# A change to a kernel

A Trainium2 kernel in raw Bass. Each change is traced through the code before it is run; then its result is given, and at the end why.

## The inputs

From the reference program:

~~~python
D_MODEL = 1024
BATCH = 1
SEQ = 512
DEPTH = 1
CHUNK = 64
Q_BLOCK = 128
N_HEADS = 8
QK_NOPE_DIM = 64
QK_ROPE_DIM = 32
V_HEAD_DIM = 64
Q_LORA_RANK = 512
KV_LORA_RANK = 256
MLA_WIDTH = N_HEADS * V_HEAD_DIM
ROPE_THETA = 10000.0
POOL_WINDOWS = (2, 4, 8, 16)
N_POOL_GROUPS = len(POOL_WINDOWS)
POOL_WIDTH = D_MODEL // 2
POOL_GROUP_DIM = POOL_WIDTH // N_POOL_GROUPS
MIX_WIDTH = MLA_WIDTH + POOL_WIDTH
IN_COLS = Q_LORA_RANK + KV_LORA_RANK + QK_ROPE_DIM + POOL_WIDTH
D_FF = 2816
LN_EPS = 1e-5
RMS_EPS = 1e-6
N_SUBLAYERS = 3
ALPHA = (2.0 * DEPTH) ** 0.25
BETA = (8.0 * DEPTH) ** -0.25
kernel_name = "hybrid_mla_multiscale_pool_macaron_deepnorm_adaln"
_drawn_inputs = setup_inputs
def setup_inputs(seed: int = 0) -> dict:
    key = jax.random.key(seed)
    ks = jax.random.split(key, 24)
    f32 = jnp.float32
    def nrm(k, shape, scale):
        return jax.random.normal(k, shape, f32) * scale
    x = jax.random.normal(ks[0], (BATCH, SEQ, D_MODEL), f32)
    c = jax.random.normal(ks[1], (BATCH, D_MODEL), f32)
    offsets = jax.random.randint(ks[2], (BATCH, 1), 0, 1024, dtype=jnp.int32)
    positions = offsets + jnp.arange(SEQ, dtype=jnp.int32)[None, :]
    return {
        'x': x,
        'c': c,
        'positions': positions,
        'ln_in_g': 1.0 + nrm(ks[3], (D_MODEL,), 0.02),
        'ln_in_b': nrm(ks[4], (D_MODEL,), 0.02),
        'w_ada': nrm(ks[5], (DEPTH, D_MODEL, N_SUBLAYERS * 3 * D_MODEL), 0.5 * D_MODEL ** -0.5),
        'b_ada': nrm(ks[6], (DEPTH, N_SUBLAYERS * 3 * D_MODEL), 0.02),
        'ffn1_w_in': nrm(ks[7], (DEPTH, D_MODEL, 2 * D_FF), D_MODEL ** -0.5),
        'ffn1_w_out': nrm(ks[8], (DEPTH, D_FF, D_MODEL), BETA * D_FF ** -0.5),
        'w_in': nrm(ks[9], (DEPTH, D_MODEL, IN_COLS), D_MODEL ** -0.5),
        'q_norm_g': 1.0 + nrm(ks[10], (DEPTH, Q_LORA_RANK), 0.02),
        'kv_norm_g': 1.0 + nrm(ks[11], (DEPTH, KV_LORA_RANK), 0.02),
        'w_uq': nrm(ks[12], (DEPTH, Q_LORA_RANK, N_HEADS * (QK_NOPE_DIM + QK_ROPE_DIM)), Q_LORA_RANK ** -0.5),
        'w_ukv': nrm(ks[13], (DEPTH, KV_LORA_RANK, N_HEADS * (QK_NOPE_DIM + V_HEAD_DIM)), KV_LORA_RANK ** -0.5),
        'pool_w': nrm(ks[14], (DEPTH, N_POOL_GROUPS, POOL_GROUP_DIM, POOL_GROUP_DIM), POOL_GROUP_DIM ** -0.5),
        'pool_b': nrm(ks[15], (DEPTH, N_POOL_GROUPS, POOL_GROUP_DIM), 0.02),
        'pool_scale': 1.0 + nrm(ks[16], (DEPTH, POOL_WIDTH), 0.02),
        'w_out': nrm(ks[17], (DEPTH, MIX_WIDTH, D_MODEL), BETA * MIX_WIDTH ** -0.5),
        'ffn2_w_in': nrm(ks[18], (DEPTH, D_MODEL, 2 * D_FF), D_MODEL ** -0.5),
        'ffn2_w_out': nrm(ks[19], (DEPTH, D_FF, D_MODEL), BETA * D_FF ** -0.5),
        'post_ln_g': 1.0 + nrm(ks[20], (DEPTH, N_SUBLAYERS, D_MODEL), 0.02),
        'post_ln_b': nrm(ks[21], (DEPTH, N_SUBLAYERS, D_MODEL), 0.02),
    }
def setup_inputs(seed=0):
    import zlib
    import numpy as np
    out = dict(_drawn_inputs(seed))
    spreads = {}
    factors = {'ln_in_g': 3.003,
     'ln_in_b': 2.864,
     'b_ada': 5.94,
     'q_norm_g': 8.0,
     'kv_norm_g': 8.0,
     'w_uq': 5.049,
     'pool_b': 8.0,
     'pool_scale': 8.0}
    for name, (base, spread) in spreads.items():
        noise = np.random.default_rng([zlib.crc32(name.encode()), seed]).standard_normal(out[name].shape)
        drawn = base * np.exp(spread * noise) if base else spread * noise
        out[name] = __import__('jax').numpy.asarray(drawn.astype(out[name].dtype))
    for name, factor in factors.items():
        out[name] = (out[name] * factor).astype(out[name].dtype)
    return out
~~~

## The kernel

This version passes the check below. Parts that the changes do not touch are left out, as marked.

~~~python
import math
from contextlib import ExitStack
import numpy as np
import concourse.bass as bass
from concourse import mybir
P = 128
TOK = 512
D = 1024
KD = D // P
D_FF = 2816
FT = D_FF // P
HEADS, NOPE, ROPE, VDIM = 8, 64, 32, 64
QR, KVR = 512, 256
KQ, KKV = QR // P, KVR // P
WINDOWS = (2, 4, 8, 16)
NPG = len(WINDOWS)
PADW = 16
CHUNK = 64
QB = TOK // P
ALPHA = 2.0 ** 0.25
LN_EPS, RMS_EPS = 1e-5, 1e-6
# ... lines 22 to 27 stand in the diff
DOWN = DPM * KD
N_PROJ = 2 + 1 + KQ + NPG
MIX = N_PROJ + 1 + 1 + HEADS // 2 + KD
F1 = 0
F1_DOWN = F1 + UP
MX = F1_DOWN + DOWN
U_KNOPE = MX + N_PROJ
U_V = U_KNOPE + 1
U_UQ = U_V + 1
U_OUT = U_UQ + HEADS // 2
F2 = MX + MIX
# ... lines 39 to 63 stand in the diff
C_QG = C_BADA + 9 * KD
C_KVG = C_QG + KQ
C_PB = C_KVG + KKV
C_PS = C_PB + NPG
C_FREQ = C_PS + NPG
C_SIGN = C_FREQ + 1
C_RCNT = C_SIGN + 1
C_ID = C_RCNT + PADW
# ... lines 72 to 77 stand in the diff
    out = []
    for b in bits:
# ... lines 80 to 97 left out
def unit_width(n):
    for down, end in ((F1_DOWN, MX), (F2_DOWN, UNITS)):
# ... lines 100 to 111 stand in the diff
    ADD, SUB, MUL = ALU.add, ALU.subtract, ALU.mult
    with ExitStack() as ctx:
        def sb(name, shape, dt=F32, where=ctx):
# ... lines 115 to 126 stand in the diff
        sq = sb("sq", [P, 2, TOK])
        var = sb("var", [P, TOK])
        y0 = sb("y0", [P, TOK])
# ... lines 130 to 153 stand in the diff
        ffn_ctx = ExitStack()
        a_hi1 = sb("a_hi1", [P, FT, TOK], F32R, ffn_ctx)
        a_lo1 = sb("a_lo1", [P, FT, TOK], F32R, ffn_ctx)
        c_act = sb("c_act", [P, D], F32, ffn_ctx)
        ada_ring = sb("ada_ring", [P, 2, D], F32, ffn_ctx)
        ffn_ctx.close()
        mix_ctx = ExitStack()
# ... lines 161 to 166 left out
        u = sb("u", [P, NPG, PADW + TOK], F32, mix_ctx)
        wsum = sb("wsum", [P, 2, PADW + TOK], F32, mix_ctx)
        Q = sb("Q", [P, HEADS, TOK], F32, mix_ctx)
        K = sb("K", [P, HEADS, TOK], F32, mix_ctx)
# ... lines 171 to 176 stand in the diff
        a_lo2 = sb("a_lo2", [P, FT, TOK], F32R, ffn_ctx)
        ffn_ctx.close()
# ... lines 179 to 184 left out
        bank = [ctx.enter_context(nc.psum_tensor(f"bank{b}", [P, TOK], F32)) for b in range(8)]
        Y0, MEAN, SQR = 4, 6, 7
# ... lines 187 to 190 left out
        s_raw = [sem(f"raw_loaded{i}") for i in range(SLOTS)]
        s_ada = [sem(f"ada_loaded{i}") for i in range(2)]
        s_adadone = sem("ada_tiles_done")
        s_cact = sem("c_act_ready")
        s_ones, s_pad = sem("ones_ready"), sem("pad_ready")
        s_hi, s_lo = sem("w_hi_done"), sem("w_lo_done")
        s_used = sem("units_used")
        s_col = sem("derived_columns")
        s_out = sem("out_stored")
        s_e = [sem(f"e_done{p}") for p in range(4)]
# ... lines 201 to 213 left out
        s_silu = [sem(f"silu_done{f}") for f in range(2)]
        s_prod = [sem(f"product_done{f}") for f in range(2)]
        s_ah = [sem(f"a_hi_done{f}") for f in range(2)]
        s_al = [sem(f"a_lo_done{f}") for f in range(2)]
# ... lines 218 to 229 left out
        s_ph, s_pl = sem("pool_hi"), sem("pool_lo")
# ... lines 231 to 233 left out
        s_pv, s_mh, s_ml = sem("pv_done"), sem("attn_hi"), sem("attn_lo")
# ... lines 235 to 237 left out
        T_Q = T_V + QB
# ... lines 239 to 247 left out
        def group_ready(eng, t):
# ... lines 249 to 252 left out
            elif t < T_PL:
                hd = t - T_Q
# ... lines 255 to 266 left out
        def _(sp):
            for i in range(2):
                sp.dma_start(x[:, 4 * i:4 * i + 4, :],
# ... lines 270 to 329 stand in the diff
            sp.wait_ge(s_out, 16 * KD)
        @block.tensor
        def _(pe):
            mm = nc.tensor.matmul
            def mm3(out, lhs, rhs, first, last):
                (lh, ll), (rh, rl) = lhs, rhs
                mm(out, lh, rh, start=first, stop=False)
                mm(out, lh, rl, start=False, stop=False)
                return mm(out, ll, rh, start=False, stop=last)
            def w(slot, col):
                return w_hi[:, slot, col:col + P], w_lo[:, slot, col:col + P]
            def h(k):
                return h_hi[:, k, :], h_lo[:, k, :]
            def first_units(base, p):
                for j in range(3):
                    pe.wait_ge(s_lo, base + j + 1)
# ... lines 346 to 370 stand in the diff
            def stats_begin(p):
                pe.wait_ge(s_acc[p], 2 * (KD - 2))
                mm(bank[MEAN][:], ones_d[:], s_sum[:], start=True, stop=False)
                mm(bank[SQR][:], ones_d[:], q_sum[:], start=True, stop=False)
            def stats_end(p):
                pe.wait_ge(s_e[p], KD)
                mm(bank[MEAN][:], ones_d[:], x[:, KD - 1, :], start=False, stop=True).then_inc(s_st[p], 1)
# ... lines 378 to 425 stand in the diff
            pe.wait_ge(s_cc[0], 1)
            for m in range(KD):
                pe.wait_ge(s_e[0], m + 1)
# ... lines 429 to 434 left out
            for t in range(3, N_PROJ):
# ... lines 436 to 442 left out
                if t == 7:
                    pe.wait_ge(s_msum, KQ)
                    mm(bank[SQR][:], ones_t[:], q_sum[:], start=True, stop=True).then_inc(s_mst, 1)
            pe.wait_ge(s_lo, U_KNOPE + 1)
            pe.wait_ge(s_ll, KKV)
            for j in range(HEADS // 2):
# ... lines 449 to 455 stand in the diff
            for j in range(QB):
# ... lines 457 to 463 stand in the diff
                               k == 0, k == KKV - 1)
                last.then_inc(s_used if j == QB - 1 else s_grp, 1)
            for hd in range(HEADS):
                t = T_Q + hd
                pe.wait_ge(s_lo, U_UQ + hd // 2 + 1)
# ... lines 469 to 475 stand in the diff
            for g in range(NPG):
# ... lines 477 to 483 left out
            for step, k, _, kt, hv, _ in attn_steps():
                if k is not None:
                    hd, i = divmod(k, QB)
# ... lines 487 to 491 left out
                if kt is not None:
                    hd, i = divmod(kt, QB)
# ... lines 494 to 499 left out
                    for j in range(i + 1):
                        last = nc.tensor.transpose(out[:, j * P:(j + 1) * P],
                                                   prob[:, kt % 3, j * P:(j + 1) * P], ident)
                    last.then_inc(s_t, 1)
                if hv is not None:
                    pe.wait_ge(s_te, QB * (hv + 1))
                    if hv >= 4:
                        pe.wait_ge(s_ml, hv - 3)
                    r0 = VDIM * (hv % 2)
                    for j in range(QB):
                        last = mm(bank[hv // 2 % 2][r0:r0 + VDIM, j * P:],
                                  V[:, j, hv * VDIM:(hv + 1) * VDIM], PT[hv % 2][:, j, j * P:],
# ... lines 512 to 533 stand in the diff
            def root(p, mean_at):
                act.wait_ge(s_st[p], mean_at)
                fn(tmp[:], bank[MEAN][:], ACT.Square).then_inc(s_rq[p], 1)
                act.wait_ge(s_rv[p], 1)
                fn(y0[:], var[:], ACT.Ln).then_inc(s_rq[p], 1)
# ... lines 539 to 547 left out
            def square(p, m):
                if m == 0:
                    return
                if m == 1:
                    act.wait_ge(s_xs[p], 1)
                    fn(q_sum[:], x[:, 0, :], ACT.Square).then_inc(s_sq[p], 1)
                act.wait_ge(s_e[p], m + 1)
# ... lines 555 to 587 stand in the diff
            act.wait_ge(s_c, 16)
            fn(c_act[:], c_act[:], ACT.Silu).then_inc(s_cact, 1)
            preload(0, ACT.Ln)
            for m in range(KD):
                act.wait_ge(s_e[0], m + 1)
                if m >= 2:
# ... lines 594 to 611 stand in the diff
                act.wait_ge(s_ma, 2 * which + 1)
# ... lines 613 to 619 stand in the diff
            act.wait_ge(s_msum, 1)
            latent(5, cq[:, 2, :], sq[:, 0, :])
            for j in range(KKV):
                act.wait_ge(s_full, j + 1)
# ... lines 624 to 642 stand in the diff
            act.wait_ge(s_cols, 16)
            fn(rope_t[64:96, :], rope_t[64:96, :], ACT.Sin, scale=-1.0,
               bias=halfpi[64:96, :]).then_inc(s_ropet, 1)
            fn(rope_t[96:128, :], r1[96:128, :], ACT.Sin,
               scale=cols[96:128, C_SIGN:C_SIGN + 1]).then_inc(s_ropet, 1)
            for j in range(QB):
                t = T_V + j
                if j == 0:
# ... lines 651 to 657 stand in the diff
                t = T_Q + hd
# ... lines 659 to 665 stand in the diff
            for step, k, _, kt, _, hm in attn_steps():
                if k is not None:
                    i = k % QB
# ... lines 669 to 673 left out
                if kt is not None:
                    hd, i = divmod(kt, QB)
# ... lines 676 to 678 left out
                    fn(PT[hd % 2][:, 0:i + 1, i * P:(i + 1) * P],
                       bank[7 if kt % 2 == 0 else 3][:, 0:(i + 1) * P]
                       .rearrange("p (j n) -> p j n", n=P), ACT.Copy).then_inc(s_te, 1)
                if hm is not None:
                    act.wait_ge(s_pv, hm + 1)
                    r0 = VDIM * (hm % 2)
# ... lines 685 to 699 stand in the diff
                fn(x[:, m, :], x[:, m, :], ACT.Identity, scale=cols[:, C_LNG + 3 * KD + m:C_LNG + 3 * KD + m + 1],
                   bias=cols[:, C_LNB + 3 * KD + m:C_LNB + 3 * KD + m + 1]).then_inc(s_hh[3], 1)
        @block.vector
        def _(dve):
            tt, ts, stt, cp = (nc.vector.tensor_tensor, nc.vector.tensor_scalar,
                               nc.vector.scalar_tensor_tensor, nc.vector.tensor_copy)
            junk_start, junk_ring = act_t[:, 0, :].bitcast(BF16), var[:].bitcast(BF16)
            def ada(slot_ap, loaded, t, prev_done, junk=junk_ring):
# ... lines 708 to 722 stand in the diff
                ncol[0] += 1
# ... lines 724 to 775 left out
            def residual(p, m, ready_at):
                if m == 0:
                    dve.wait_ge(s_res[p - 1], KD)
                dve.wait_ge(s_used, ready_at)
# ... lines 780 to 782 left out
                if m >= 1:
# ... lines 784 to 809 stand in the diff
                    derive_in(1)
# ... lines 811 to 825 stand in the diff
                residual(p, KD - 1, base + UP + DPM * KD)
                root(p, 2)
                normalise(p, h_too=p < 3)
# ... lines 829 to 836 left out
            for t in range(ADA_FIRST // 2):
                ada(ada_first[:, t, :], (s_ada1[t // 4], 16), t, t if t else None,
                    junk_start)
            root(0, KD)
# ... lines 841 to 848 stand in the diff
            col(ts(qg[:], cols[:, C_QG:C_QG + KQ], SM_SCALE, None, MUL))
            for m in range(KD):
# ... lines 851 to 857 stand in the diff
                ts(var[:], src, scale, RMS_EPS, MUL, ADD).then_inc(s_mv, 1)
                dve.wait_ge(s_ma, 2 * which + 2)
                tt(tmp[:], y0[:], y0[:], MUL).then_inc(s_mv, 1)
                dve.wait_ge(s_mv, b + 2)
                stt(tmp[:], tmp[:], -0.5, var[:], MUL, MUL).then_inc(s_mv, 1)
# ... lines 863 to 888 left out
            def rope_high_parts():
# ... lines 890 to 894 left out
                rp(stt(r3, k2, PI22_PARTS[1], r3, MUL, ADD))
            def rope_sum():
                rp(tt(r1, r1, r2, ADD))
# ... lines 898 to 904 stand in the diff
            dve.wait_ge(s_pos, 16)
            cp(kr[64:128, :], bank[2][64:128, :]).then_inc(s_evd, 1)
            lo_after(MX + 2)
# ... lines 908 to 964 left out
            for step, k, kn, _, _, hm in attn_steps():
# ... lines 966 to 973 left out
                if kn is not None:
# ... lines 975 to 979 left out
                    ts(pr, pr, pinv[:, kn:kn + 1], None, MUL).then_inc(s_p, 1)
                if hm is not None:
                    dve.wait_ge(s_mh, hm + 1)
                    r0 = VDIM * (hm % 2)
# ... lines 984 to 995 stand in the diff
            tt, ts = nc.gpsimd.tensor_tensor, nc.gpsimd.tensor_scalar
            def h_split(p):
                for m in range(KD):
                    pool.wait_ge(s_hh[p], m + 1)
                    tt(h_lo[:, m, :], act_t[:, m % 2, :], h_hi[:, m, :].bitcast(F32), SUB)\
                        .then_inc(s_hl[p], 1)
# ... lines 1002 to 1017 stand in the diff
                for m in range(KD):
                    tt(x[:, m, :], x[:, m, :], shift[:], SUB).then_inc(s_xs[p], 1)
                for m in range(1, KD - 1):
                    pool.wait_ge(s_e[p], m + 1)
                    if m == 1:
                        pool.wait_ge(s_xs[p], 1)
                        tt(s_sum[:], x[:, 0, :], x[:, 1, :], ADD).then_inc(s_acc[p], 1)
                    else:
                        pool.wait_ge(s_acc[p], 2 * m - 2)
                        tt(s_sum[:], s_sum[:], x[:, m, :], ADD).then_inc(s_acc[p], 1)
# ... lines 1028 to 1035 stand in the diff
            nc.gpsimd.memset(halfpi[:], math.pi / 2).then_inc(s_ones, 1)
            h_split(0)
            ffn(0, 1, a_hi1, a_lo1)
# ... lines 1039 to 1058 left out
            def windows(g):
                pool.wait_ge(s_pad, 1)
                pool.wait_ge(s_evd, 2 + g)
                src, end = u[:, g, :], PADW + TOK
                for d in range(g + 1):
                    s, dst = 1 << d, wsum[:, d % 2, :]
                    win(tt(dst[:, 2 * s - 1:end], src[:, 2 * s - 1:end], src[:, s - 1:end - s], ADD))
                    src = dst
# ... lines 1067 to 1088 left out
def kernel(**inputs):
# ... lines 1090 to 1095 left out
    units = np.zeros((UNITS, P, UNIT), np.float32)
    for base, w_in, w_out in ((F1, "ffn1_w_in", "ffn1_w_out"), (F2, "ffn2_w_in", "ffn2_w_out")):
# ... lines 1098 to 1110 left out
    units[U_KNOPE] = ukv[..., :NOPE].transpose(1, 0, 2, 3).reshape(P, UNIT)
    units[U_V] = ukv[..., NOPE:].transpose(1, 0, 2, 3).reshape(P, UNIT)
# ... lines 1113 to 1125 left out
    cols = np.concatenate([
        by_tile(a["ln_in_g"]), by_tile(a["post_ln_g"][0]), by_tile(a["ln_in_b"]),
        by_tile(a["post_ln_b"][0]), by_tile(a["b_ada"][0]), by_tile(a["q_norm_g"][0]),
        by_tile(a["kv_norm_g"][0]), by_tile(a["pool_b"][0]), by_tile(a["pool_scale"][0]), const], 1)
# ... lines 1130 to 1140 left out
    args = [nc.dram_tensor(k, v.shape, mybir.dt.from_np(v.dtype), kind="ExternalInput").ap()
            for k, v in arrays.items()]
    args.append(nc.dram_tensor("outT", (KD, P, TOK), mybir.dt.float32, kind="ExternalOutput").ap())
# ... lines 1144 to 1146 left out
~~~

## The check

Each version is built for the chip and then run in the instruction-level simulator with its race detector on. The run must end, and the outputs must be finite and agree with the reference within bounds. A version can fail by a data race, a semaphore race, a deadlock, NaN or inf, wrong values, a read of memory that it has not written, or a refusal by the build. The simulator fills memory that was never written with NaN and refuses most reads of bytes that still belong to an earlier tile. The race detector takes semaphore waits and drains, with what follows from them, as order. Queue order serves between TensorE's matmuls and transposes, except in the row-tile case below; on another engine it does not order a compute instruction's write after an earlier compute instruction's read, whatever the distance. It also counts as data races, when nothing orders them, two engines on one PSUM bank and 32-partition quadrant, reads included; two matmuls from different row tiles of one tiling mode into one bank and quadrant; and two Pool instructions in which different Q7 cores both read or both write the same 16 partitions, the cores being counted from each operand's start partition. A wait on an engine's compute instruction covers its earlier compute instructions. Most reads of SBUF or PSUM bytes last written under another tensor's name are refused, padding included.

## Change 1, to the kernel above

~~~diff
--- before.py
+++ after.py
@@ -22,6 +22,7 @@
 SM_SCALE = (NOPE + ROPE) ** -0.5
 MASKED = -3.0e38
 SLOTS = 4
+LEAD = 3
 UNIT = KD * P
 UP = 2 * FT
 DPM = 3
@@ -39,25 +40,6 @@
 F2_DOWN = F2 + UP
 UNITS = F2_DOWN + DOWN
 LAST_K = FT - 8 * (DPM - 1)
-def _slots():
-    out, base = [], 0
-    for n in range(UNITS):
-        if n == F1_DOWN or n == F2_DOWN:
-            base = out[n - SLOTS]
-        if F1_DOWN <= n < MX:
-            out.append((base + (n - F1_DOWN) % DPM) % SLOTS)
-        elif n >= F2_DOWN:
-            out.append((base + (n - F2_DOWN) % DPM) % SLOTS)
-        elif n == MX:
-            out.append((base + DPM) % SLOTS)
-        elif n == 0:
-            out.append(0)
-        else:
-            out.append((out[-1] + 1) % SLOTS)
-    return out
-SLOT = _slots()
-PREV = [max((m for m in range(n) if SLOT[m] == SLOT[n]), default=None) for n in range(UNITS)]
-FILL = [sum(SLOT[m] == SLOT[n] for m in range(n + 1)) for n in range(UNITS)]
 C_LNG = 0
 C_LNB = C_LNG + 4 * KD
 C_BADA = C_LNB + 4 * KD
@@ -72,6 +54,7 @@
 COLS = C_ID + P
 ADA = 9 * KD
 ADA_FIRST = 2 * KD
+RING_TILES = ADA - ADA_FIRST
 POOLED = [sum(d + 1 + 3 for d in range(g + 1)) for g in range(NPG)]
 MAGIC = 1.5 * 2.0 ** 23
 def _parts(value, bits):
@@ -100,12 +83,6 @@
         if down <= n < end and (n - down) % DPM == DPM - 1:
             return LAST_K * P
     return UNIT
-def affine(f, i, lo, hi):
-    if isinstance(i, int):
-        return f(i)
-    base, step = f(lo), (f(lo + 1) - f(lo) if hi - lo > 1 else 0)
-    assert all(f(k) == base + step * (k - lo) for k in range(lo, hi)), "not affine"
-    return i * step + (base - step * lo)
 def build(nc, xT, wunits, ada_w, c_rows, pos_rows, cols_dram, pool_w, outT):
     F32, F32R, BF16, I32 = (mybir.dt.float32, mybir.dt.float32r, mybir.dt.bfloat16, mybir.dt.int32)
     ALU, ACT, AX = mybir.AluOpType, mybir.ActivationFunctionType, mybir.AxisListType
@@ -115,12 +92,19 @@
             return where.enter_context(nc.sbuf_tensor(name, shape, dt))
         def sem(name):
             return ctx.enter_context(nc.semaphore(name))
+        cols = sb("cols", [P, COLS])
+        mod = sb("mod", [P, ADA])
+        modb = sb("modb", [P, ADA])
+        qg = sb("qg", [P, KQ])
+        halfpi = sb("halfpi", [P, 1])
+        unused = sb("unused", [P, 6])
+        page = sb("page", [P, 16])
         h_hi = sb("h_hi", [P, KD, TOK], F32R)
         h_lo = sb("h_lo", [P, KD, TOK], F32R)
         x = sb("x", [P, KD, TOK])
-        raw = sb("raw", [P, SLOTS, UNIT])
         w_hi = sb("w_hi", [P, SLOTS, UNIT], F32R)
         w_lo = sb("w_lo", [P, SLOTS, UNIT], F32R)
+        raw = sb("raw", [P, SLOTS, UNIT])
         act_t = sb("act_t", [P, 2, TOK])
         s_sum = sb("s_sum", [P, TOK])
         q_sum = sb("q_sum", [P, TOK])
@@ -130,24 +114,16 @@
         tmp = sb("tmp", [P, TOK])
         rstd = sb("rstd", [P, TOK])
         shift = sb("shift", [P, TOK])
-        cols = sb("cols", [P, COLS])
-        mod = sb("mod", [P, ADA])
-        modb = sb("modb", [P, ADA])
         scale1 = sb("scale1", [P, 3, KD])
         G = sb("G", [P, 3, KD])
-        B0 = sb("B0", [P, 3, KD])
+        B0 = scale1
         B = sb("B", [P, 3, KD])
         gate = sb("gate", [P, 3, KD])
         ag = sb("ag", [P, 3, KD])
         ab = sb("ab", [P, 3, KD])
-        qg = sb("qg", [P, KQ])
         ones_t = sb("ones_t", [P, P])
         ones_d = sb("ones_d", [P, P])
-        nmax = sb("nmax", [P, HEADS * QB])
-        psums = sb("psums", [P, HEADS * QB])
-        pinv = sb("pinv", [P, HEADS * QB])
-        halfpi = sb("halfpi", [P, 1])
-        unused = sb("unused", [P, 6])
+        margin = sb("margin", [P, 80])
         ident = cols[:, C_ID:C_ID + P]
         with ExitStack() as start:
             ada_first = sb("ada_first", [P, ADA_FIRST, D], F32, start)
@@ -171,6 +147,9 @@
         V = sb("V", [P, QB, HEADS * VDIM], F32, mix_ctx)
         pt_even = sb("pt_even", [P, QB, TOK], F32, mix_ctx)
         poolw = sb("poolw", [P, NPG * P], F32, mix_ctx)
+        nmax = sb("nmax", [P, HEADS * QB], F32, mix_ctx)
+        psums = sb("psums", [P, HEADS * QB], F32, mix_ctx)
+        pinv = sb("pinv", [P, HEADS * QB], F32, mix_ctx)
         mix_ctx.close()
         ffn_ctx = ExitStack()
         a_hi2 = sb("a_hi2", [P, FT, TOK], F32R, ffn_ctx)
@@ -270,60 +249,33 @@
                              xT[4 * i:4 * i + 4].rearrange("t p n -> p t n")).then_inc(s_x[i], 16)
             sp.dma_start(c_act[:], c_rows).then_inc(s_c, 16)
             sp.dma_start(cols[:], cols_dram).then_inc(s_cols, 16)
-            def unit(f, i=0, lo=0, hi=1, j=None):
-                n0 = f(i) if isinstance(i, int) else f(lo)
-                slot = SLOT[n0]
-                width = unit_width(n0)
-                if PREV[n0] is not None:
-                    sp.wait_ge(s_lo, affine(lambda k: PREV[f(k)] + 1, i, lo, hi))
-                src = wunits[affine(f, i, lo, hi)] if isinstance(i, int) else \
-                    wunits[bass.ds(affine(f, i, lo, hi), 1)].rearrange("a p n -> p (a n)")
-                sp.dma_start(raw[:, slot, 0:width], src[:, 0:width]).then_inc(s_raw[slot], 16)
-            def ada(f, i, lo, hi):
-                s = (f(i) if isinstance(i, int) else f(lo)) % 2
-                if not (isinstance(i, int) and f(i) < 2):
-                    sp.wait_ge(s_adadone, affine(lambda k: ADA_FIRST + f(k) - 1, i, lo, hi))
-                t = affine(lambda k: ADA_FIRST + f(k), i, lo, hi)
-                src = ada_w[t] if isinstance(i, int) else \
-                    ada_w[bass.ds(t, 1)].rearrange("a p n -> p (a n)")
-                sp.dma_start(ada_ring[:, s, :], src).then_inc(s_ada[s], 16)
+            def unit(n):
+                slot, width = n % SLOTS, unit_width(n)
+                if n >= SLOTS:
+                    sp.wait_ge(s_lo, n - SLOTS + 1)
+                sp.dma_start(raw[:, slot, 0:width], wunits[n][:, 0:width]).then_inc(s_raw[slot], 16)
+            def ada(a):
+                if a >= 2:
+                    sp.wait_ge(s_adadone, ADA_FIRST + a - 1)
+                sp.dma_start(ada_ring[:, a % 2, :], ada_w[ADA_FIRST + a]).then_inc(s_ada[a % 2], 16)
             for i in range(4):
                 sp.dma_start(ada_first[:, 4 * i:4 * i + 4, :],
                              ada_w[4 * i:4 * i + 4].rearrange("t p n -> p t n")).then_inc(s_ada1[i], 16)
-                unit(lambda k: i)
+                unit(i)
             for a in range(2):
-                ada(lambda k: a, 0, 0, 1)
-            def up_loads(base, i, lo, hi, with_ada):
-                for ff in range(2):
-                    for j in range(2):
-                        unit(lambda k: base + 4 * k + 2 * ff + j + SLOTS, i, lo, hi)
-                    if with_ada:
-                        for j in range(2):
-                            ada(lambda k: 4 * k + 2 * ff + j + 2, i, lo, hi)
-            LASTB = FT // 2 - 1
-            up_loads(F1, 0, 0, 1, True)
-            with sp.Fori(1, LASTB) as i:
-                up_loads(F1, i, 1, LASTB, True)
-            up_loads(F1, LASTB, 0, 1, True)
-            for m in range(KD - 1):
-                for n in range(F1_DOWN + DPM * (m + 1) + 1, F1_DOWN + DPM * (m + 2) + 1):
-                    unit(lambda k: n)
-                for a in (2 * FT + 2 * m + 2, 2 * FT + 2 * m + 3):
-                    if a < ADA - ADA_FIRST:
-                        ada(lambda k: a, 0, 0, 1)
-            for n in range(MX + 1, MX + SLOTS):
-                unit(lambda k: n)
+                ada(a)
+            for n in range(SLOTS, SLOTS + LEAD):
+                unit(n)
+            for n in range(MX):
+                unit(n + SLOTS + LEAD)
+                if n + 2 < RING_TILES:
+                    ada(n + 2)
             sp.wait_ge(s_adadone, ADA)
             sp.wait_ge(s_used, MX)
             sp.dma_start(poolw[:], pool_w).then_inc(s_poolw, 16)
             sp.dma_start(pos_i, pos_rows).then_inc(s_pos, 16)
-            for n in range(MX + SLOTS, F2 + SLOTS):
-                unit(lambda k: n)
-            with sp.Fori(0, LASTB) as i:
-                up_loads(F2, i, 0, LASTB, False)
-            up_loads(F2, LASTB, 0, 1, False)
-            for n in range(F2 + UP + SLOTS, UNITS):
-                unit(lambda k: n)
+            for n in range(MX + SLOTS + LEAD, UNITS):
+                unit(n)
             for m in range(KD):
                 sp.wait_ge(s_hh[3], m + 1)
                 sp.dma_start(outT[m], x[:, m, :]).then_inc(s_out, 16)
@@ -346,25 +298,26 @@
                 for k in range(KD):
                     pe.wait_ge(s_hh[p], k + 1)
                     for j in range(3):
-                        wh, wl = w(SLOT[base + j], k * P)
+                        wh, wl = w((base + j) % SLOTS, k * P)
                         mm(bank[j][:], wh, h_hi[:, k, :], start=k == 0, stop=False)
                         mm(bank[j][:], wl, h_hi[:, k, :], start=False, stop=False)
                     pe.wait_ge(s_hl[p], k + 1)
                     for j in range(3):
-                        wh, _ = w(SLOT[base + j], k * P)
+                        wh, _ = w((base + j) % SLOTS, k * P)
                         last = mm(bank[j][:], wh, h_lo[:, k, :], start=False, stop=k == KD - 1)
                         if k == KD - 1:
                             last.then_inc(s_used, 1)
-            def whole_unit(n0, out):
+            def whole_unit(n, out):
                 for k in range(KD):
-                    last = mm3(out, w(SLOT[n0], k * P), h(k), k == 0, k == KD - 1)
+                    last = mm3(out, w(n % SLOTS, k * P), h(k), k == 0, k == KD - 1)
                 last.then_inc(s_used, 1)
-            def up(base, ffn, i, lo, hi, units=range(4)):
-                for j in units:
-                    pe.wait_ge(s_lo, affine(lambda k: base + 4 * k + j + 1, i, lo, hi))
-                    if j % 2 == 0 and not (isinstance(i, int) and i == 0):
-                        pe.wait_ge(s_prod[ffn], affine(lambda k: 2 * k + j // 2 - 1, i, lo, hi))
-                    whole_unit(base + 4 * lo + j, bank[j][:])
+            def up(base, f, t, halves=range(2)):
+                for j in halves:
+                    n = base + 2 * t + j
+                    pe.wait_ge(s_lo, n + 1)
+                    if j == 0 and t >= 2:
+                        pe.wait_ge(s_prod[f], t - 1)
+                    whole_unit(n, bank[2 * (t % 2) + j][:])
             def shift_mean(p):
                 pe.wait_ge(s_e[p], 1)
                 mm(bank[MEAN][:], ones_t[:], x[:, 0, :], start=True, stop=True).then_inc(s_cm[p], 1)
@@ -378,48 +331,38 @@
                 pe.wait_ge(s_sq[p], KD)
                 mm(bank[SQR][:], ones_d[:], sq[:, (KD - 1) % 2, :], start=False, stop=True)\
                     .then_inc(s_st[p], 1)
-            def down_tile(base, per, p, rhs, k_last, i, lo, hi, par, m0=None, ready=None):
-                y = bank[Y0 + par][:]
+            def down_tile(base, per, p, rhs, k_last, m, ready):
+                y = bank[Y0 + m % 2][:]
                 for j in range(per):
-                    pe.wait_ge(s_lo, affine(lambda k: base + per * (2 * k + par) + j + 1, i, lo, hi))
-                    if j == 0 and (m0 is None or m0 >= 2):
-                        pe.wait_ge(s_e[p], affine(lambda k: 2 * k + par - 1, i, lo, hi))
-                    slot = SLOT[base + per * (2 * lo + par) + j]
+                    n = base + per * m + j
+                    pe.wait_ge(s_lo, n + 1)
+                    if j == 0 and m >= 2:
+                        pe.wait_ge(s_e[p], m - 1)
                     for kk in range(k_last if j == per - 1 else KD):
                         k = KD * j + kk
-                        if m0 == 0 and ready is not None and ready(k) is not None:
+                        if m == 0 and ready(k) is not None:
                             pe.wait_ge(*ready(k))
-                        if m0 == 1 and k == (4 if per == 1 else KD):
+                        if m == 1 and k == (4 if per == 1 else KD):
                             shift_mean(p)
-                        if m0 == KD - 1 and k == KD * (per - 1) + 4:
+                        if m == KD - 1 and k == KD * (per - 1) + 4:
                             stats_begin(p)
-                        last = mm3(y, w(slot, kk * P), rhs(k), k == 0,
+                        last = mm3(y, w(n % SLOTS, kk * P), rhs(k), k == 0,
                                    j == per - 1 and kk == k_last - 1)
                     last.then_inc(s_used, 1)
-            def down(base, per, p, rhs, k_last, ready, loop):
-                for m in range(2):
-                    down_tile(base, per, p, rhs, k_last, 0, 0, 1, m, m, ready)
-                if loop:
-                    with pe.Fori(1, KD // 2 - 1) as i:
-                        for par in range(2):
-                            down_tile(base, per, p, rhs, k_last, i, 1, KD // 2 - 1, par)
-                else:
-                    for m in range(2, KD - 2):
-                        down_tile(base, per, p, rhs, k_last, m // 2, m // 2, 0, m % 2, m)
-                for m in range(KD - 2, KD):
-                    down_tile(base, per, p, rhs, k_last, m // 2, m // 2, 0, m % 2, m)
+            def down(base, per, p, rhs, k_last, ready):
+                for m in range(KD):
+                    down_tile(base, per, p, rhs, k_last, m, ready)
                 stats_end(p)
             def ffn(base, f, p, a_hi, a_lo):
                 first_units(base, p)
-                up(base, f, 0, 0, 1, units=(3,))
-                with pe.Fori(1, FT // 2) as i:
-                    up(base, f, i, 1, FT // 2)
+                up(base, f, 1, halves=(1,))
+                for t in range(2, FT):
+                    up(base, f, t)
                 def ready(k):
                     if k % 8 == 0 and k < 16:
                         return s_al[f], k + 8
                     return (s_al[f], k + 1) if k >= 16 else None
-                down(base + UP, DPM, p + 1, lambda k: (a_hi[:, k, :], a_lo[:, k, :]), LAST_K,
-                     ready, True)
+                down(base + UP, DPM, p + 1, lambda k: (a_hi[:, k, :], a_lo[:, k, :]), LAST_K, ready)
             pe.wait_ge(s_ones, 2)
             pe.wait_ge(s_x[0], 16)
             mm(bank[MEAN][:], ones_t[:], x[:, 0, :], start=True, stop=True).then_inc(s_cm[0], 1)
@@ -449,7 +392,7 @@
                 t = T_KN + j
                 emptied(pe, t - 4)
                 for k in range(KKV):
-                    last = mm3(bank[t % 4][:], w(SLOT[U_KNOPE], (k * 4 + j) * P),
+                    last = mm3(bank[t % 4][:], w(U_KNOPE % SLOTS, (k * 4 + j) * P),
                                (ckvn_hi[:, k, :], ckvn_lo[:, k, :]), k == 0, k == KKV - 1)
                 last.then_inc(s_used if j == HEADS // 2 - 1 else s_grp, 1)
             pe.wait_ge(s_lo, U_V + 1)
@@ -457,7 +400,7 @@
                 t = T_V + j
                 emptied(pe, t - 4)
                 for k in range(KKV):
-                    sl, c0 = SLOT[U_V], k * HEADS * VDIM
+                    sl, c0 = U_V % SLOTS, k * HEADS * VDIM
                     last = mm3(bank[t % 4][:],
                                (ckvn_hi[:, k, j * P:(j + 1) * P], ckvn_lo[:, k, j * P:(j + 1) * P]),
                                (w_hi[:, sl, c0:c0 + HEADS * VDIM], w_lo[:, sl, c0:c0 + HEADS * VDIM]),
@@ -469,7 +412,7 @@
                 pe.wait_ge(s_ll, KKV + KQ)
                 emptied(pe, t - 4)
                 for k in range(KQ):
-                    last = mm3(bank[t % 4][:], w(SLOT[U_UQ + hd // 2], (hd % 2 * KQ + k) * P),
+                    last = mm3(bank[t % 4][:], w((U_UQ + hd // 2) % SLOTS, (hd % 2 * KQ + k) * P),
                                (cqn_hi[:, k, :], cqn_lo[:, k, :]), k == 0, k == KQ - 1)
                 last.then_inc(s_used if hd % 2 else s_grp, 1)
             pe.wait_ge(s_poolw, 16)
@@ -512,22 +455,20 @@
                                   start=j == 0, stop=j == QB - 1)
                     last.then_inc(s_pv, 1)
             down(U_OUT, 1, 2, h, KD,
-                 lambda k: {0: (s_ml, HEADS), HEADS // 2: (s_pl, NPG)}.get(k), False)
+                 lambda k: {0: (s_ml, HEADS), HEADS // 2: (s_pl, NPG)}.get(k))
             ffn(F2, 1, 2, a_hi2, a_lo2)
-        def act_hi(act, f, i=0, lo=0, hi=1):
-            n0 = f(i) if isinstance(i, int) else f(lo)
-            act.wait_ge(s_raw[SLOT[n0]], affine(lambda k: 16 * FILL[f(k)], i, lo, hi))
-            if PREV[n0] is not None:
-                act.wait_ge(s_used, affine(lambda k: PREV[f(k)] + 1, i, lo, hi))
-            w_ = unit_width(n0)
-            nc.scalar.activation(w_hi[:, SLOT[n0], 0:w_], raw[:, SLOT[n0], 0:w_], ACT.Copy)\
+        def act_hi(act, n):
+            slot, width = n % SLOTS, unit_width(n)
+            act.wait_ge(s_raw[slot], 16 * (n // SLOTS + 1))
+            if n >= SLOTS:
+                act.wait_ge(s_used, n - SLOTS + 1)
+            nc.scalar.activation(w_hi[:, slot, 0:width], raw[:, slot, 0:width], ACT.Copy)\
                 .then_inc(s_hi, 1)
-        def dve_lo(dve, f, i=0, lo=0, hi=1):
-            n0 = f(i) if isinstance(i, int) else f(lo)
-            dve.wait_ge(s_hi, affine(lambda k: f(k) + 1, i, lo, hi))
-            w_ = unit_width(n0)
-            nc.vector.tensor_tensor(w_lo[:, SLOT[n0], 0:w_], raw[:, SLOT[n0], 0:w_],
-                                    w_hi[:, SLOT[n0], 0:w_].bitcast(F32), SUB).then_inc(s_lo, 1)
+        def dve_lo(dve, n):
+            slot, width = n % SLOTS, unit_width(n)
+            dve.wait_ge(s_hi, n + 1)
+            nc.vector.tensor_tensor(w_lo[:, slot, 0:width], raw[:, slot, 0:width],
+                                    w_hi[:, slot, 0:width].bitcast(F32), SUB).then_inc(s_lo, 1)
         @block.scalar
         def _(act):
             fn = nc.scalar.activation
@@ -555,33 +496,28 @@
                 if m >= 3:
                     act.wait_ge(s_acc[p], 2 * (m - 2))
                 fn(sq[:, m % 2, :], x[:, m, :], ACT.Square).then_inc(s_sq[p], 1)
-            def up(base, f, a_hi, i, lo, hi):
-                for ff in range(2):
-                    act.wait_ge(s_used, affine(lambda k: base + 4 * k + 2 * ff + 1, i, lo, hi))
-                    if not (isinstance(i, int) and i == 0):
-                        act.wait_ge(s_al[f], affine(lambda k: 2 * k + ff - 1, i, lo, hi))
-                    fn(act_t[:, ff, :], bank[2 * ff][:], ACT.Silu).then_inc(s_silu[f], 1)
-                    for j in range(2):
-                        if isinstance(i, int) and base + 4 * i + 2 * ff + j + SLOTS >= base + UP + DPM:
-                            continue
-                        act_hi(act, lambda k: base + 4 * k + 2 * ff + j + SLOTS, i, lo, hi)
-                    act.wait_ge(s_prod[f], affine(lambda k: 2 * k + ff + 1, i, lo, hi))
-                    t = affine(lambda k: 2 * k + ff, i, lo, hi)
-                    dst = a_hi[:, t, :] if isinstance(i, int) else \
-                        a_hi[:, bass.ds(t, 1), :].rearrange("p a n -> p (a n)")
-                    fn(dst, act_t[:, ff, :], ACT.Copy).then_inc(s_ah[f], 1)
+            def up(base, f, a_hi):
+                for t in range(FT + 1):
+                    if t < FT:
+                        act_hi(act, base + 2 * t + LEAD)
+                    if t >= 1:
+                        act.wait_ge(s_prod[f], t)
+                        fn(a_hi[:, t - 1, :], act_t[:, (t - 1) % 2, :], ACT.Copy).then_inc(s_ah[f], 1)
+                    if t < FT:
+                        act.wait_ge(s_used, base + 2 * t + 1)
+                        if t >= 2:
+                            act.wait_ge(s_al[f], t - 1)
+                        fn(act_t[:, t % 2, :], bank[2 * (t % 2)][:], ACT.Silu).then_inc(s_silu[f], 1)
+                        act_hi(act, base + 2 * t + 1 + LEAD)
             def ffn(base, f, p, a_hi):
-                up(base, f, a_hi, 0, 0, 1)
-                with act.Fori(1, FT // 2 - 1) as i:
-                    up(base, f, a_hi, i, 1, FT // 2 - 1)
-                up(base, f, a_hi, FT // 2 - 1, 0, 1)
+                up(base, f, a_hi)
                 for m in range(KD):
-                    units = [base + UP + DPM * (m + 1) + j for j in range(DPM)]
-                    for j, n in enumerate(units):
+                    for j in range(DPM):
+                        n = base + UP + DPM * m + j + LEAD
                         if j == DPM - 1 and m < KD - 1:
                             square(p, m)
                         if n < UNITS:
-                            act_hi(act, lambda k: n)
+                            act_hi(act, n)
                 preload(2 + f, ACT.Ln)
                 square(p, KD - 1)
                 root(p, 1)
@@ -594,18 +530,17 @@
                     act.wait_ge(s_st[0], m - 1)
                 fn(sq[:, m % 2, :], x[:, m, :], ACT.Square).then_inc(s_sq[0], 1)
             root(0, KD)
-            for n in range(SLOTS):
-                act_hi(act, lambda k: n)
+            for n in range(LEAD):
+                act_hi(act, n)
             preload(1, ACT.Silu)
             h_split(0)
             ffn(F1, 0, 1, a_hi1)
             h_split(1)
-            act_hi(act, lambda k: MX + 3)
             def latent(t, dst, sq_dst):
                 act.wait_ge(s_used, MX + t + 1)
                 fn(dst, bank[t % 4][:], ACT.Copy)
                 fn(sq_dst, bank[t % 4][:], ACT.Square).then_inc(s_eva, 1)
-                act_hi(act, lambda k: MX + t + SLOTS)
+                act_hi(act, MX + t + LEAD)
             def rms_root(which):
                 act.wait_ge(s_mv, 4 * which + 1)
                 fn(y0[:], var[:], ACT.Ln).then_inc(s_ma, 1)
@@ -613,7 +548,7 @@
                 fn(y0[:], y0[:], ACT.Exp, scale=-0.5).then_inc(s_ma, 1)
             latent(0, ckv[:, 0, :], s_sum[:])
             latent(1, ckv[:, 1, :], sq[:, 0, :])
-            act_hi(act, lambda k: MX + 2 + SLOTS)
+            act_hi(act, MX + 2 + LEAD)
             latent(3, cq[:, 0, :], q_sum[:])
             latent(4, cq[:, 1, :], sq[:, 1, :])
             rms_root(0)
@@ -624,19 +559,19 @@
                 fn(ckvn_hi[:, j, :], ckv[:, j, :], ACT.Copy).then_inc(s_lh, 1)
             act.wait_ge(s_msum, 2)
             latent(6, cq[:, 3, :], sq[:, 1, :])
-            act_hi(act, lambda k: MX + 7 + SLOTS)
+            act_hi(act, MX + 7 + LEAD)
             rms_root(1)
             for j in range(KQ):
                 act.wait_ge(s_full, KKV + j + 1)
                 fn(cqn_hi[:, j, :], cq[:, j, :], ACT.Copy).then_inc(s_lh, 1)
-            act_hi(act, lambda k: MX + 8 + SLOTS)
-            act_hi(act, lambda k: MX + 9 + SLOTS)
-            act_hi(act, lambda k: MX + 10 + SLOTS)
+            act_hi(act, MX + 8 + LEAD)
+            act_hi(act, MX + 9 + LEAD)
+            act_hi(act, MX + 10 + LEAD)
             for j in range(HEADS // 2):
                 t = T_KN + j
                 group_ready(act, t)
                 fn(K[0:NOPE, 2 * j, :], bank[t % 4][0:NOPE, :], ACT.Copy).then_inc(s_eva, 1)
-            act_hi(act, lambda k: U_KNOPE + SLOTS)
+            act_hi(act, U_KNOPE + LEAD)
             act.wait_ge(s_rope, ROPE_STEPS)
             fn(rope_t[64:96, :], r1[64:96, :], ACT.Abs).then_inc(s_ropet, 1)
             act.wait_ge(s_ropet, 1)
@@ -651,7 +586,7 @@
                     act.wait_ge(s_krp, 3)
                 group_ready(act, t)
                 fn(V[:, j, :], bank[t % 4][:], ACT.Copy).then_inc(s_eva, 1)
-            act_hi(act, lambda k: U_V + SLOTS)
+            act_hi(act, U_V + LEAD)
             fn(K[64:96, :, :], act_t[64:96, 1:2, :].to_broadcast([32, HEADS, TOK]), ACT.Copy)\
                 .then_inc(s_kall, 1)
             for hd in range(HEADS):
@@ -659,7 +594,7 @@
                 group_ready(act, t)
                 fn(Q[0:NOPE, hd, :], bank[t % 4][0:NOPE, :], ACT.Copy).then_inc(s_eva, 1)
                 if hd % 2:
-                    act_hi(act, lambda k: U_UQ + hd // 2 + SLOTS)
+                    act_hi(act, U_UQ + hd // 2 + LEAD)
             for g in range(NPG):
                 act.wait_ge(s_evd, sum("d" in b for b in BY[:T_PL + g + 1]))
                 fn(h_hi[:, HEADS // 2 + g, :], act_t[:, g % 2, :], ACT.Copy).then_inc(s_ph, 1)
@@ -685,15 +620,13 @@
                     fn(h_hi[r0:r0 + VDIM, hm // 2, :], bank[hm // 2 % 2][r0:r0 + VDIM, :],
                        ACT.Copy).then_inc(s_mh, 1)
             for m in range(KD):
-                if m < KD - 1:
-                    act_hi(act, lambda k: U_OUT + m + SLOTS)
+                act_hi(act, U_OUT + m + LEAD)
                 if m == KD - 1:
                     preload(4, ACT.Ln)
                 square(2, m)
             root(2, 1)
             preload(5, ACT.Silu)
             h_split(2)
-            act_hi(act, lambda k: F2 + 3)
             ffn(F2, 1, 3, a_hi2)
             for m in range(KD):
                 act.wait_ge(s_nx[3], 2 * m + 2)
@@ -708,15 +641,10 @@
                 dve.wait_ge(*loaded)
                 if prev_done is not None:
                     dve.wait_ge(s_adadone, prev_done)
-                dst = mod[:, t:t + 1] if isinstance(t, int) else mod[:, bass.ds(t, 1)]
-                stt(junk, slot_ap, 1.0, c_act[:], MUL, MUL, accum_out=dst)\
+                stt(junk, slot_ap, 1.0, c_act[:], MUL, MUL, accum_out=mod[:, t:t + 1])\
                     .then_inc(s_adadone, 1)
-            def ada_ring_tile(f, i, lo, hi):
-                a0 = f(i) if isinstance(i, int) else f(lo)
-                ada(ada_ring[:, a0 % 2, :],
-                    (s_ada[a0 % 2], affine(lambda k: 16 * (f(k) // 2 + 1), i, lo, hi)),
-                    affine(lambda k: ADA_FIRST + f(k), i, lo, hi),
-                    affine(lambda k: ADA_FIRST + f(k), i, lo, hi))
+            def ada_ring_tile(a):
+                ada(ada_ring[:, a % 2, :], (s_ada[a % 2], 16 * (a // 2 + 1)), ADA_FIRST + a, ADA_FIRST + a)
             ncol = [0]
             def col(ins):
                 ins.then_inc(s_col, 1)
@@ -784,26 +712,20 @@
                     dve.wait_ge(s_xs[p], m + 1)
                 stt(x[:, m, :], bank[Y0 + m % 2][:], gate[:, p - 1, m:m + 1], x[:, m, :], MUL, ADD)\
                     .then_inc(s_e[p], 1)
-            def up(base, f, with_ada, i, lo, hi):
-                for ff in range(2):
+            def product(base, f, t):
+                dve.wait_ge(s_silu[f], t + 1)
+                dve.wait_ge(s_used, base + 2 * t + 2)
+                tt(act_t[:, t % 2, :], act_t[:, t % 2, :], bank[2 * (t % 2) + 1][:], MUL)\
+                    .then_inc(s_prod[f], 1)
+            def ffn(base, f, p):
+                for t in range(FT + 1):
                     for j in range(2):
-                        if with_ada and j == 0:
-                            ada_ring_tile(lambda k: 4 * k + 2 * ff, i, lo, hi)
-                        skip = isinstance(i, int) and 4 * i + 2 * ff + j + SLOTS >= UP + DPM
-                        if not skip:
-                            dve_lo(dve, lambda k: base + 4 * k + 2 * ff + j + SLOTS, i, lo, hi)
-                        if j == 0:
-                            dve.wait_ge(s_silu[f], affine(lambda k: 2 * k + ff + 1, i, lo, hi))
-                            dve.wait_ge(s_used, affine(lambda k: base + 4 * k + 2 * ff + 2, i, lo, hi))
-                            tt(act_t[:, ff, :], act_t[:, ff, :], bank[2 * ff + 1][:], MUL)\
-                                .then_inc(s_prod[f], 1)
-                    if with_ada:
-                        ada_ring_tile(lambda k: 4 * k + 2 * ff + 1, i, lo, hi)
-            def ffn(base, f, p):
-                up(base, f, f == 0, 0, 0, 1)
-                with dve.Fori(1, FT // 2 - 1) as i:
-                    up(base, f, f == 0, i, 1, FT // 2 - 1)
-                up(base, f, f == 0, FT // 2 - 1, 0, 1)
+                        if t < FT:
+                            dve_lo(dve, base + 2 * t + j + LEAD)
+                            if f == 0:
+                                ada_ring_tile(2 * t + j)
+                        if j == 0 and t >= 1:
+                            product(base, f, t - 1)
                 if f == 0:
                     dve.wait_ge(s_adadone, ADA_FIRST + 2 * FT)
                     derive_gate(0)
@@ -811,15 +733,15 @@
                     derive_gate(1)
                 for m in range(KD):
                     for j in range(DPM):
-                        n = base + UP + DPM * (m + 1) + j
+                        n = base + UP + DPM * m + j + LEAD
                         if j == DPM - 1 and m < KD - 1:
                             residual(p, m, base + UP + DPM * (m + 1))
                         if n < UNITS:
-                            dve_lo(dve, lambda k: n)
-                        a = 2 * FT + 2 * m + j
-                        if f == 0 and j < 2 and a < ADA - ADA_FIRST:
-                            ada_ring_tile(lambda k: a, 0, 0, 1)
-                    if f == 0 and m == KD - 2:
+                            dve_lo(dve, n)
+                        a = UP + DPM * m + j
+                        if f == 0 and a < RING_TILES:
+                            ada_ring_tile(a)
+                    if f == 0 and m == KD - 3:
                         dve.wait_ge(s_adadone, ADA)
                         derive_in(2)
                         derive_gate(2)
@@ -841,8 +763,9 @@
             normalise(0, h_too=False)
             for t in range(ADA_FIRST // 2, ADA_FIRST):
                 ada(ada_first[:, t, :], (s_ada1[t // 4], 16), t, t, junk_start)
-                if t % 2:
-                    dve_lo(dve, lambda k: (t - ADA_FIRST // 2) // 2)
+                n = (t - ADA_FIRST // 2) // 2
+                if t % 2 and n < LEAD:
+                    dve_lo(dve, n)
             dve.wait_ge(s_adadone, ADA_FIRST)
             dve.wait_ge(s_cols, 16)
             derive_in(0)
@@ -851,7 +774,7 @@
                 h_full(0, m)
             ffn(F1, 0, 1)
             def lo_after(n):
-                dve_lo(dve, lambda k: n + SLOTS)
+                dve_lo(dve, n + LEAD)
             def rms_newton(which, src, scale):
                 dve.wait_ge(s_mst, which + 1)
                 b = 4 * which
@@ -898,7 +821,6 @@
                 rp(tt(r1, r1, r3, ADD))
                 reduce_angle(r1)
                 rp(ts(r1, r1, PI_CLAMP, -PI_CLAMP, ALU.min, ALU.max))
-            dve_lo(dve, lambda k: MX + 3)
             lo_after(MX)
             lo_after(MX + 1)
             dve.wait_ge(s_used, MX + 3)
@@ -984,12 +906,10 @@
                     tt(h_lo[r0:r0 + VDIM, hm // 2, :], bank[hm // 2 % 2][r0:r0 + VDIM, :],
                        h_hi[r0:r0 + VDIM, hm // 2, :].bitcast(F32), SUB).then_inc(s_ml, 1)
             for m in range(KD):
-                if m < KD - 1:
-                    lo_after(U_OUT + m)
+                lo_after(U_OUT + m)
                 residual(2, m, U_OUT + m + 1)
             root(2, 2)
             normalise(2)
-            dve_lo(dve, lambda k: F2 + 3)
             ffn(F2, 1, 3)
         @block.gpsimd
         def _(pool):
@@ -1002,16 +922,10 @@
                 for m in range(KD):
                     ts(x[:, m, :], x[:, m, :], ag[:, p, m:m + 1], ab[:, p, m:m + 1], MUL, ADD)\
                         .then_inc(s_res[p], 1)
-            def a_split(f, a_hi, a_lo, i, lo, hi):
-                for ff in range(2):
-                    pool.wait_ge(s_ah[f], affine(lambda k: 2 * k + ff + 1, i, lo, hi))
-                    t = affine(lambda k: 2 * k + ff, i, lo, hi)
-                    if isinstance(i, int):
-                        hi_, lo_ = a_hi[:, t, :], a_lo[:, t, :]
-                    else:
-                        hi_, lo_ = (z[:, bass.ds(t, 1), :].rearrange("p a n -> p (a n)")
-                                    for z in (a_hi, a_lo))
-                    tt(lo_, act_t[:, ff, :], hi_.bitcast(F32), SUB).then_inc(s_al[f], 1)
+            def a_split(f, a_hi, a_lo, t):
+                pool.wait_ge(s_ah[f], t + 1)
+                tt(a_lo[:, t, :], act_t[:, t % 2, :], a_hi[:, t, :].bitcast(F32), SUB)\
+                    .then_inc(s_al[f], 1)
             def sums(p):
                 pool.wait_ge(s_cc[p], 1)
                 pool.wait_ge(s_res[p - 1], KD)
@@ -1028,8 +942,8 @@
                     pool.wait_ge(s_sq[p], m + 1)
                     tt(q_sum[:], q_sum[:], sq[:, m % 2, :], ADD).then_inc(s_acc[p], 1)
             def ffn(f, p, a_hi, a_lo):
-                with pool.Fori(0, FT // 2) as i:
-                    a_split(f, a_hi, a_lo, i, 0, FT // 2)
+                for t in range(FT):
+                    a_split(f, a_hi, a_lo, t)
                 sums(p)
             nc.gpsimd.memset(ones_t[:], 1.0 / P).then_inc(s_ones, 1)
             nc.gpsimd.memset(ones_d[:], 1.0 / D).then_inc(s_ones, 1)
~~~

### Trace

**Step 1. Hunks in order.**
- Constants: `LEAD = 3` and `RING_TILES` arrive; `_slots`, `SLOT`, `PREV`, `FILL` and `affine` go. Slots become `n % SLOTS`.
- SBUF: `cols`, `mod`, `modb`, `qg`, `halfpi`, `unused` move to the front. `page` and `margin` are added. `raw` follows `w_lo`. `B0 = scale1`. `nmax`, `psums`, `pinv` go to `mix_ctx`.
- SP: one linear order of `unit` and `ada`; waits on `s_lo`, `s_adadone`.
- PE: unrolled `up`/`down_tile`, banks 0-3 and 4-5.
- ACT: `act_hi` runs three units ahead; `up` puts the copy of t-1 before the Silu of t.
- DVE: `dve_lo` three ahead, `product` one trip late, ring tiles 44-55 in the down phase at three per m, `derive_in(2)` at m = 5.
- Pool: `a_split` unrolled.

**Step 2. Constants.** UP = 44, MX = 68, U_KNOPE = 79, U_V = 80, U_UQ = 81, U_OUT = 85, F2 = 93, UNITS = 161, ADA = 72, RING_TILES = 56.

**Step 3. Space.** Six 16384-byte tensors give 98304. `act_t` to `shift` add 22528. Small tensors: 1184+576+16+4+24+64+576+1024+320 = 3788. Common part: 124620. The old common part has B0 (96) and the three attention columns (384) but lacks `page` and `margin` (384): 124716. FFN1 region: 45056+45056+4096+8192 = 102400. Mix region, taking the six hidden lines 161-166 as the hi, lo and plain latents (36864), is 63872+36864+384 = 101120, still below. The total shrinks by 96 bytes, from a version that was allocated.

**Step 4. Are the moved columns read before being written?** `nmax`, `psums`, `pinv` now lie where `ada_ring` lay. Their attention writers are in unseen lines, but the visible reads are late (`pinv[:, kn:kn + 1]`), and the visible Pool start-up memsets touch only `ones_t`, `ones_d`, `halfpi`. The last ring reader is fenced by `sp.wait_ge(s_adadone, ADA)`, and PE goes to pool weights behind `s_poolw`. FFN2 takes 90112 bytes and does not reach them.

**Step 5. Slot recycling.** Unit n loads `raw[n%4]` after `s_lo >= n-3`, so unit n-4's low part is done; that one waited `s_hi`, so ACT's read is done too. Only one load per `s_raw[slot]` is in flight, and 16*(n//4+1) is its count. ACT overwrites `w_hi` after `s_used >= n-3`; PE's use of n-4 followed `s_lo`, which covers DVE's read of `w_hi`. DVE's `w_lo` write follows through `s_hi`. Narrow units (768 columns) are read only for kk < 6.

**Step 6. Start of FFN1.** ACT and DVE process units 0-2. PE's `first_units` uses banks 0,1,2 and brings `s_used` to 3. ACT t=0: hi 3 (no used wait), Silu of bank 0 at used 1, hi 4. DVE: lo 3, ring 0, lo 4, ring 1. PE: unit 3 into bank 3 at lo 4. DVE t=1: lo 5, ring 2, product 0, lo 6. ACT t=1: hi 5, `s_prod >= 1`, copy 0, used 3, Silu of bank 2, hi 6. Does lo 6 wait on ACT waiting for a later product? No: product 0 stands before lo 6.

**Step 7. Middle trip t.** DVE lo 2t+3 needs hi 2t+3, which needs used 2t, so PE unit 2t-1: its lo is done and its product wait (t-2) is satisfied. Then `product(t-1)`. ACT then copies t-1, waits used 2t+1 (unit 2t: lo ready, prod t-1) and `s_al >= t-1`, which Pool meets from `s_ah`. Then hi 2t+4, lo 2t+4. For t=10: lo 23, used 20, product 9, used 21, lo 24. It advances.

**Step 8. PSUM and `act_t`.** PE rewrites bank 2(t%2) after `s_prod >= t-1`, hence product t-2, which followed Silu t-2. Both readers are done. Silu t overwrites `act_t[t%2]` after Pool's `s_al` of t-2, itself after ACT's copy. Silu and product read different banks. For t = 0,1 the `s_used` wait follows PE's `s_hl` waits, so Pool's `h_split` reads are done.

**Step 9. SP order against ring tiles.** `ada(a)` stands behind `unit(a+5)`, needing lo >= a+2, and behind `s_adadone >= 16+a-1`. DVE reaches ring a having s_lo = a+4, all earlier tiles issued. The same holds for a = 44 to 55, where DVE's preceding lo is a+3. Ring slot a%2 was last read by a-2, included in the count. Unit n is behind `ada(n-6)`, needing tiles through n-8: done. `junk_ring` lies in `var`; each write waits for the previous tile.

**Step 10. Down phase.** At t=21 the units end at 46; down begins at 47 and ends at 70. DVE at (m,j=2) has lo through 48+3m, and residual m needs units through 46+3m. ACT's `square` stands at the matching place. At m=7, PE's `stats_begin` wants acc 12, made from squares and residuals through m=6. ACT hi 70 needs used 67, so unit 66 only. No cycle. `derive_gate(0)` waits 60 = 16+44 tiles, all issued; ADA is complete at m=3, before the wait at m=5.

**Step 11. Mixing.** Units 68-70 serve `first_units`. `latent(0)` makes hi 71 with used 68; `latent(3)` waits unit 71, already handled by `lo_after(MX)`. Unit 75 loads once SP passes used 68 and lo 72. ACT has hi 78 before `rms_root(1)`, while the t == 7 statistics need unit 75 only. Could a hidden DVE line wait for a unit whose `lo_after` is later, now that the lead is one shorter? Lines 908-964 are left out; the printed ACT order leaves room. hi 79-81 need used 76-78. Hi 84 through 87 follow odd heads. U_OUT m makes hi 88+m with used 85+m, ending at 95 = F2+2.

**Step 12. FFN2 and end.** F2 units 93-95 are in slots 1,2,3 everywhere. Up ends at 139, down makes 140-160, and `n < UNITS` stops m=7. SP loads through 160. No unit is skipped or doubled.

**Step 13. `B0 = scale1`.** Is the in-place product ordered after G's read of `scale1`? The Trainium skill describes no same-engine guarantee strong enough to replace a wait here. `derive_in` and the rest of `col` are left out; `ncol[0] += 1` beside `then_inc(s_col, 1)` shows a counted chain, yet the wait itself is unseen. If G were formed after B0 the values would be wrong; if no wait or explicit drain separates them, the `B0` write would not be ordered after G's read. No printed line shows either.

**Step 14. Weighing.** Every printed wait chain closes. The riskiest new access is the aliased `B0` write, whose closing wait is not visible. The riskiest printed one, ACT's `w_hi` rewrite, is closed by `act.wait_ge(s_used, n - SLOTS + 1)`. A pass is the forecast, with the alias and the shorter lead in unseen DVE lines as the remaining risk.

Verdict before the run: it passes the check (chance of passing: 77 in 100).

### Result

The version passed the check. It also gave the right result on a Trainium2 chip.

## Why change 1 passed

A near version read memory that it had not written, or went out of bounds:

~~~text
RuntimeError: Attempt to read data for sbuf tensor w_lo (id: 18) accessed memory that's potentially conflicting with
  - raw (line 92, 
~~~

From that version to this one (the hunks that bear on the fault; 5 others are left out):

~~~diff
--- before.py
+++ after.py
@@ -22,6 +22,6 @@
 SM_SCALE = (NOPE + ROPE) ** -0.5
 MASKED = -3.0e38
-SLOTS = 6
-LEAD = 4
+SLOTS = 4
+LEAD = 3
 UNIT = KD * P
 UP = 2 * FT
@@ -104,7 +104,6 @@
         x = sb("x", [P, KD, TOK])
         w_hi = sb("w_hi", [P, SLOTS, UNIT], F32R)
-        with ExitStack() as landing:
-            raw = sb("raw", [P, SLOTS, UNIT], F32, landing)
         w_lo = sb("w_lo", [P, SLOTS, UNIT], F32R)
+        raw = sb("raw", [P, SLOTS, UNIT])
         act_t = sb("act_t", [P, 2, TOK])
         s_sum = sb("s_sum", [P, TOK])
@@ -254,5 +253,5 @@
                 slot, width = n % SLOTS, unit_width(n)
                 if n >= SLOTS:
-                    sp.wait_ge(s_used, n - SLOTS + 1)
+                    sp.wait_ge(s_lo, n - SLOTS + 1)
                 sp.dma_start(raw[:, slot, 0:width], wunits[n][:, 0:width]).then_inc(s_raw[slot], 16)
             def ada(a):
@@ -462,4 +461,6 @@
             slot, width = n % SLOTS, unit_width(n)
             act.wait_ge(s_raw[slot], 16 * (n // SLOTS + 1))
+            if n >= SLOTS:
+                act.wait_ge(s_used, n - SLOTS + 1)
             nc.scalar.activation(w_hi[:, slot, 0:width], raw[:, slot, 0:width], ACT.Copy)\
                 .then_inc(s_hi, 1)
~~~

The place where it could most easily break is the recycling of `raw`, `w_hi` and `w_lo`, now by `n % SLOTS`. In this version `raw = sb("raw", [P, SLOTS, UNIT])` has its own bytes. A reload waits for `sp.wait_ge(s_lo, n - SLOTS + 1)`, so the low part of unit n-4 is finished. `act.wait_ge(s_used, n - SLOTS + 1)` holds the rewrite of `w_hi` until PE has used that unit; DVE's `w_lo` write follows through `s_hi`.

The near version allocated `raw` inside the `landing` stack, which closed before `w_lo` was allocated, so both names could take the same range. Its reload waited on `s_used`, which orders it after PE's use of unit n - SLOTS. The message refuses a read for `w_lo` as "potentially conflicting with" `raw`. The pair is likely PE's weight read against a landing load; the cut message shows neither the instruction nor the slot. The rule behind the message is the check's own: most reads of bytes last written under another tensor's name are refused. Dropping the nested stack removes the overlap, but a unit that `dve_lo` skipped would still be wrong in `w_lo`. The unit order closes too: the mix's last prefetch is unit 95 = F2+2, and FFN2 continues at 96. The chip run was also right.

The trace in hindsight. Step 5 closed the waits of the recycling, with steps 6, 7, 9 and 10 closing the order. Recounted: common part 124620 bytes against 124716; lo 23 needs used 20; ring tile 55 falls at m = 3, j = 2; FFN1's last prefetch is unit 70 and the kernel's last is 160. Step 3 assumed the sizes behind left-out lines, and step 4 rested on unseen attention writers. Step 11 left the shorter lead in DVE's hidden lines open, and step 13 left open the wait between G's read of `scale1` and the `B0` write. The pass shows that the simulator found no fault in either; the lines themselves stay unprinted. The trace did not single out `raw` having its own bytes as a protection, though step 3 counted it apart.

To carry over. When the slot count, the prefetch lead and the placement of a weight ring change together, check that no unit is skipped or doubled in the split order, so that `dve_lo` has written each unit under the name `w_lo` before PE reads it, and that each reload and rewrite waits for the last reader of unit n - SLOTS.
